# A change to a kernel

A Trainium2 kernel in raw Bass. Each change is traced through the code before it is run; then its result is given, and at the end why.

## The inputs

From the reference program:

~~~python
D_MODEL = 1024
BATCH = 1
SEQ = 512
DEPTH = 2
CHUNK = 64
D_MIX = D_MODEL
GDN_HEADS = 4
GDN_HEAD_DIM = 128
GDN_WIDTH = GDN_HEADS * GDN_HEAD_DIM
GDN_CONV = 4
CONV_WIDTH = D_MIX - GDN_WIDTH
CONV_KERNEL = 31
D_FF = 2816
NORM_EPS = 1e-6
Q0 = 0
K0 = Q0 + GDN_WIDTH
V0 = K0 + GDN_WIDTH
Z0 = V0 + GDN_WIDTH
A0 = Z0 + GDN_WIDTH
B0 = A0 + GDN_HEADS
G0 = B0 + GDN_HEADS
IN_COLS = G0 + 2 * CONV_WIDTH
kernel_name = "hybrid_gdn_conformer_conv_macaron"
_drawn_inputs = setup_inputs
def setup_inputs(seed: int = 0) -> dict:
    key = jax.random.key(seed)
    ks = jax.random.split(key, 24)
    L, D = DEPTH, D_MODEL
    nrm = lambda k, s, fan: jax.random.normal(k, s, jnp.float32) * (fan ** -0.5)
    gain = lambda k, s: 1.0 + 0.05 * jax.random.normal(k, s, jnp.float32)
    dt = jnp.exp(jax.random.uniform(ks[9], (L, GDN_HEADS), jnp.float32, math.log(1e-3), math.log(1e-1)))
    return {
        "x": jax.random.normal(ks[0], (BATCH, SEQ, D), jnp.float32),
        "ffn1_norm_pre": gain(ks[1], (L, D)),
        "ffn1_w_in": nrm(ks[2], (L, D, 2 * D_FF), D),
        "ffn1_w_out": nrm(ks[3], (L, D_FF, D), D_FF),
        "ffn1_norm_post": gain(ks[4], (L, D)),
        "mix_norm_pre": gain(ks[5], (L, D)),
        "mix_w_in": nrm(ks[6], (L, D, IN_COLS), D),
        "gdn_conv_w": nrm(ks[7], (L, GDN_CONV, 3 * GDN_WIDTH), GDN_CONV),
        "gdn_a_log": jnp.log(jax.random.uniform(ks[8], (L, GDN_HEADS), jnp.float32, 1.0, 16.0)),
        "gdn_dt_bias": dt + jnp.log(-jnp.expm1(-dt)),
        "gdn_out_norm": gain(ks[10], (L, GDN_HEAD_DIM)),
        "cm_dw_w": nrm(ks[11], (L, CONV_KERNEL, CONV_WIDTH), CONV_KERNEL),
        "cm_dw_b": 0.02 * jax.random.normal(ks[12], (L, CONV_WIDTH), jnp.float32),
        "cm_ln_g": gain(ks[13], (L, CONV_WIDTH)),
        "cm_ln_b": 0.02 * jax.random.normal(ks[14], (L, CONV_WIDTH), jnp.float32),
        "mix_w_out": nrm(ks[15], (L, D_MIX, D), D_MIX),
        "mix_norm_post": gain(ks[16], (L, D)),
        "ffn2_norm_pre": gain(ks[17], (L, D)),
        "ffn2_w_in": nrm(ks[18], (L, D, 2 * D_FF), D),
        "ffn2_w_out": nrm(ks[19], (L, D_FF, D), D_FF),
        "ffn2_norm_post": gain(ks[20], (L, D)),
        "block_norm": gain(ks[21], (L, D)),
    }
def setup_inputs(seed=0):
    import zlib
    import numpy as np
    out = dict(_drawn_inputs(seed))
    spreads = {}
    factors = {'cm_ln_b': 3.093}
    for name, (base, spread) in spreads.items():
        noise = np.random.default_rng([zlib.crc32(name.encode()), seed]).standard_normal(out[name].shape)
        drawn = base * np.exp(spread * noise) if base else spread * noise
        out[name] = __import__('jax').numpy.asarray(drawn.astype(out[name].dtype))
    for name, factor in factors.items():
        out[name] = (out[name] * factor).astype(out[name].dtype)
    return out
~~~

## The kernel

This version passes the check below. Parts that the changes do not touch are left out, as marked.

~~~python
from contextlib import ExitStack
import concourse.bass as bass
from concourse import mybir
F32 = mybir.dt.float32
F32R = mybir.dt.float32r
BF16 = mybir.dt.bfloat16
ALU = mybir.AluOpType
ACT = mybir.ActivationFunctionType
AX_X = mybir.AxisListType.X
P = 128
SLOTS = 4
EPS = 1e-6
class Steps:
    def __init__(self, eng, sem):
        self.eng, self.sem, self.n = eng, sem, 0
# ... lines 16 to 23 left out
def trunk_kernel(nc, x, ffn1_norm_pre, ffn1_w_in, ffn1_w_out, ffn1_norm_post, mix_norm_pre, mix_w_in,
# ... lines 25 to 27 left out
    L, D = ffn1_norm_pre.shape
    T = x.shape[1]
# ... lines 30 to 34 left out
    CW = cm_dw_w.shape[2]
    KD = D // P
    KF = FF // P
    NC = T // P
    CT = CW // P
# ... lines 40 to 43 left out
    OUT_PARTS = [(0, 8), (8, 7), (15, 7)]
    FFN_U = IN_U + len(OUT_PARTS) * KD
    MIX_IN_U = 2 * CT + 4 * H
    MIX_U = MIX_IN_U + KD
    UNITS = 2 * FFN_U + MIX_U
    UBASE = [0, FFN_U + MIX_U]
# ... lines 50 to 57 left out
    GAINS = [ffn1_norm_pre, ffn1_norm_post, mix_norm_pre, mix_norm_post, ffn2_norm_pre, ffn2_norm_post,
             block_norm]
    G_F1PRE, G_F1POST, G_MPRE, G_MPOST, G_F2PRE, G_F2POST, G_BLOCK = range(0, 7 * KD, KD)
    C_QKV = 7 * KD
    C_DWB = C_QKV + GTAPS * 3 * H
    C_LNG, C_LNB, C_OUT = C_DWB + CT, C_DWB + 2 * CT, C_DWB + 3 * CT
# ... lines 64 to 66 left out
    NCONST = ROWS_A + ROWS_B
# ... lines 68 to 83 left out
    xt = at("xt", [P, KD, T], F32, o_x)
    xh = at("xh", [P, KD, T], F32R, o_xh)
    xl = at("xl", [P, KD, T], F32R, o_xl)
    yg = at("yg", [P, KD, T], F32, o_xh)
    raw = at("raw", [P, SLOTS, 8, P], F32, o_raw)
    wh = at("wh", [P, SLOTS, 8, P], F32R, o_wh)
    wl = at("wl", [P, SLOTS, 8, P], F32R, o_wl)
# ... lines 91 to 101 left out
    xin = at("xin", [P, NC, D], F32, o_h)
# ... lines 103 to 163 left out
    ident = const("ident", [P, P])
    ones = const("ones", [P, P])
# ... lines 166 to 172 left out
    call = const("call", [P, L, NCONST])
# ... lines 174 to 181 left out
    warm = const("warm", [P, 1])
    rmix = const("rmix", [P, NC])
    eps = const("eps", [P, 1])
# ... lines 185 to 188 left out
    crows = at("crows", [P, L, 2, P], F32, o_h + NC * D * 4)
    assert base + co[0] <= nc.sbuf_usable_end, (base + co[0], nc.sbuf_usable_end)
    ctx = ExitStack()
    with ctx:
        def psum(name, shape):
            return ctx.enter_context(nc.psum_tensor(name, shape, F32))
        res = psum("res", [P, 4, T])
        sb = psum("sb", [P, 2, T])
        stat, bc = sb[:, 0, :], sb[:, 1, :]
        pq = psum("pq", [P, 2, T])
        turned = [pq[:, 0, :], pq[:, 1, :], bc[:, :], stat[:, :]]
        def sem(name):
            return ctx.enter_context(nc.semaphore(name))
        raw_full = [sem(f"raw_full{i}") for i in range(SLOTS)]
# ... lines 203 to 209 stand in the diff
        S_CC = 4 * L
        s_xturn, s_cturn, s_negA = sem("s_xturn"), sem("s_cturn"), sem("s_negA")
        x_turned, upd_ready = sem("x_turned"), sem("upd_ready")
        x_ready, xh_ready, xs_ready = sem("x_ready"), sem("xh_ready"), sem("xs_ready")
        xsq_ready, ysq_ready, xsum, ysum = sem("xsq_ready"), sem("ysq_ready"), sem("xsum"), sem("ysum")
        block_ready = sem("block_ready")
        ssq_full, root_ready, col_ready, bc_full = sem("ssq_full"), sem("root_ready"), sem("col_ready"), sem("bc_full")
        rs_ready = sem("rs_ready")
        gate_scaled, pair_free, silu_done, h_ready = sem("gate_scaled"), sem("pair_free"), sem("silu_done"), sem("h_ready")
        y_done = sem("y_done")
        ylast_sq = sem("ylast_sq")
# ... lines 221 to 256 left out
        NXR = 3 * KD
# ... lines 258 to 264 left out
        def in_bank(b):
            return res[:, b, :] if b < 4 else pq[:, b - 4, :]
        first_bank = [[0, 2, 0] if l % 2 == 0 else [2, 0, 0] for l in range(L)]
        assert L <= 2
        def unit_bank(r, stage, l):
            return r if r in (4, 5) else (first_bank[l][stage] + (r if r < 4 else r - 6)) % 4
        Z_U = 2 * CT + 3 * H
        def head_bank(h, l):
            return unit_bank(Z_U - H + h, 1, l)
        def turn_bank(k, g, l):
            return in_bank(head_bank(2 * g, l)) if k == 0 else res[:, 2 * g, :]
        def z_bank(n):
            return bc[:, :] if n == 0 else res[:, n % 2, :]
        def key_bank(h):
# ... lines 279 to 284 stand in the diff
        def row_banks(c):
            return (pq[:], sb[:], res[:, 2:4, :], res[:, 0:2, :])[c]
        def one_row(banks):
            return banks.rearrange("p b t -> p (b t)")
        assert first_bank[L - 1][2] == 0
        ffn_w = [(ffn1_w_in, ffn1_w_out), (ffn2_w_in, ffn2_w_out)]
        block = ctx.enter_context(nc.Block())
        def load_constants(eng, l, rows_sem, heads_sem):
            rows = [(0, G_ * KD, g[l].rearrange("(r p) -> r p", p=P)) for G_, g in enumerate(GAINS)]
            rows += [(0, C_QKV, gdn_conv_w[l].rearrange("k (r p) -> (k r) p", p=P)),
                     (0, C_DWB, cm_dw_b[l].rearrange("(r p) -> r p", p=P)),
                     (0, C_LNG, cm_ln_g[l].rearrange("(r p) -> r p", p=P)),
# ... lines 297 to 303 stand in the diff
            eng.dma_start(wabr[:, l, :, :],
# ... lines 305 to 312 stand in the diff
            for l in range(L):
# ... lines 314 to 328 stand in the diff
                        two_pairs(i)
                    if f == 1 and l == L - 1:
                        for k in range(KF):
                            sp.wait_ge(lo_full, l * UNITS + UBASE[f] + IN_U + k + 1)
                            sp.dma_start(raw[:, k % SLOTS, :, :].rearrange("p a b -> p (a b)"),
                                         ffn2_w_out[l, k * P:(k + 1) * P, :]).then_inc(raw_full[k % SLOTS], 16)
                            if k == KF // 2:
                                sp.wait_ge(h_ready, L * NP)
                                for n, g in enumerate((ffn2_norm_post, block_norm)):
                                    sp.dma_start(grow[:, n, :], g[l:l + 1, :].broadcast_to([P, D])).then_inc(s_gain, 16)
                        return
                    with sp.Fori(0, KD // 4) as i:
                        for q in range(4):
                            for part, (k0, nk) in enumerate(OUT_PARTS):
                                n = q * 3 + part
# ... lines 344 to 348 left out
                for r in range(MIX_U):
                    if r < 2 * CT:
                        col = G0 + (r // 2) * P + (r % 2) * CW
                    else:
                        h, which = (r - 2 * CT) % H, (r - 2 * CT) // H
                        col = ((K0, V0, 0, Z0)[which] if r < MIX_IN_U else 0) + h * P
                    if r < MIX_IN_U:
                        src = w_mix[l, :, :, col:col + P]
                    else:
                        src = w_mo[l, :, :, (r - MIX_IN_U) * P:(r - MIX_IN_U + 1) * P]
                    if r - SLOTS in ADDED:
                        sp.wait_ge(added[r % SLOTS], 16 * added_count(r - SLOTS, l))
                        sp.dma_start(raw[:, r % SLOTS, :, :], src).then_inc(raw_full[r % SLOTS], 16)
# ... lines 362 to 364 left out
            for c in range(NC):
                for half in range(2):
                    cols = slice(half * T, (half + 1) * T)
                    sp.wait_ge(row_out_ready, 2 * c + half + 1)
                    sp.dma_start(out[0, c * P:(c + 1) * P, cols], xin[:, c, cols]).then_inc(s_out, 16)
            sp.wait_ge(s_out, 16 * NC * 2)
        @block.gpsimd
        def _(pool):
            pool.memset(ident[:], 0.0).then_inc(s_seed, 1)
            pool.memset(ones[:], 1.0).then_inc(s_seed, 1)
            pool.memset(eps[:], EPS).then_inc(s_seed, 1)
            pool.memset(pmask[:], 1.0).then_inc(s_seed, 1)
            pool.wait_ge(s_seed, 4)
            pool.affine_select(out=ident[:], in_=ident[:], compare_op=ALU.not_equal, fill=1.0, base=0,
                               pattern=[[-1, P]], channel_multiplier=1).then_inc(s_mask, 1)
            pool.affine_select(out=upper[:], in_=ones[:], compare_op=ALU.is_ge, fill=0.0, base=0,
                               pattern=[[1, P]], channel_multiplier=-1).then_inc(s_mask, 1)
            pool.affine_select(out=lowst[:], in_=ones[:], compare_op=ALU.is_ge, fill=0.0, base=-1,
                               pattern=[[-1, P]], channel_multiplier=1).then_inc(s_mask, 1)
            for n, s in enumerate(LEVELS[1:]):
                v = pmask[:, n, :].rearrange("p (b e) -> p b e", e=s)
                pool.affine_select(out=v, in_=v, compare_op=ALU.is_ge, fill=0.0, base=0,
                                   pattern=[[-s, P // s], [0, s]], channel_multiplier=1).then_inc(s_mask, 1)
                pool.wait_ge(s_mask, 4 + 2 * n)
                pool.affine_select(out=v, in_=v, compare_op=ALU.is_ge, fill=0.0, base=s - 1,
                                   pattern=[[s, P // s], [0, s]], channel_multiplier=-1).then_inc(s_mask, 1)
            pool.memset(never[:], 0.0).then_inc(s_seed, 1)
            pool.memset(identb[:], 0.0).then_inc(s_seed, 1)
            pool.memset(fold[:], 0.0).then_inc(s_seed, 1)
            pool.wait_ge(s_seed, 7)
            pool.affine_select(out=never[:], in_=never[:], compare_op=ALU.is_ge, fill=-32768.0, base=0,
                               pattern=[[1, P]], channel_multiplier=-1).then_inc(s_mask, 1)
            pool.affine_select(out=identb[:], in_=identb[:], compare_op=ALU.not_equal, fill=1.0, base=0,
                               pattern=[[-1, P]], channel_multiplier=1).then_inc(s_mask, 1)
            pool.affine_select(out=fold[:], in_=fold[:], compare_op=ALU.not_equal, fill=1.0, base=0,
                               pattern=[[-1, 2 * H]], channel_multiplier=1).then_inc(s_mask, 1)
            pool.wait_ge(s_mask, 3 + 2 * 6 + 3)
            pool.affine_select(out=fold[:], in_=fold[:], compare_op=ALU.not_equal, fill=1.0, base=-2 * H,
                               pattern=[[-1, 2 * H]], channel_multiplier=1).then_inc(s_mask, 1)
            for l in range(L):
                for n, r in enumerate(ADDED):
                    pool.wait_ge(minus_hi, l * len(ADDED) + n + 1)
                    pool.dma_start(wl[:, r % SLOTS, :, :].bitcast(F32), raw[:, r % SLOTS, :, :],
                                   accum_op=ALU.add).then_inc(added[r % SLOTS], 16)
# ... lines 409 to 429 stand in the diff
                return pe.matmul(bank, wl[:, slot, j, :], hi, start=False, stop=last)
            def token_sums(src, at0=0, first=True, last=True, chunks=range(NC)):
                for c in chunks:
                    mm = pe.matmul(stat[:, at0 + c:at0 + c + 1], src[:, c * P:(c + 1) * P], ones[:, 0:1],
                                   start=first and c == 0, stop=last, skip_group_check=True)
# ... lines 435 to 443 left out
            def y_sums(stage, l):
                pe.wait_ge(ysum, l * NYQ + (stage + 1) * (KD - 2))
                token_sums(acc[:], last=False)
                for part, chunks in enumerate(HALVES):
                    pe.wait_ge(ylast_sq, (3 * l + stage) * 2 + part + 1)
# ... lines 449 to 457 stand in the diff
                return mm
            def spread(q, l):
                pe.wait_ge(col_ready, rows_before(l, q) + 1)
                if q == 1 and l == 0:
                    pe.wait_ge(s_cc, S_CC)
                spread_column(rmix if q == 2 else rcol).then_inc(bc_full, 1)
                if q % 2:
                    idle_products(9)
            def spread_block(l):
                pe.wait_ge(rs_ready, l * 3 + 1)
                pe.wait_ge(col_ready, rows_before(l, 0) + 2)
                spread_column(rblk).then_inc(bc_full, 1)
            def first_units(u0, stage, stat_q, l):
# ... lines 471 to 479 stand in the diff
                for k in range(KD if stage or l else 0):
                    pe.wait_ge(xh_ready, l * NXS + stage * KD + k + 1)
                    for n in range(3):
                        if k == 0:
                            pe.wait_ge(lo_full, l * UNITS + (u0 + n + 1 + SLOTS))
                        pe.matmul(banks[n], wh[:, n, k, :], xh[:, k, :], start=k == 0, stop=False)
                        pe.matmul(banks[n], wl[:, n, k, :], xh[:, k, :], start=False, stop=False)
                    pe.wait_ge(xs_ready, l * NXS + stage * KD + k + 1)
                    for n in range(3):
                        mm = pe.matmul(banks[n], wh[:, n, k, :], xl[:, k, :], start=False, stop=k == KD - 1)
                        if k == KD - 1:
# ... lines 491 to 496 stand in the diff
                mm.then_inc(unit_done, 1)
                for n in (4, 5):
                    pe.wait_ge(lo_full, l * UNITS + (u0 + n + 1 + SLOTS))
                    for k in range(KD):
                        if (n, k) == ((4, 6) if two else (4, 1)):
                            x_sums(stage, l)
                        if (n, k) == ((5, 4) if two else (4, 4)):
                            spread(stat_q, l)
                        mm = tile(in_bank(n), n % SLOTS, k, xh[:, k, :], xl[:, k, :], k == 0, k == KD - 1)
                    mm.then_inc(unit_done, 1)
                if two:
# ... lines 508 to 515 stand in the diff
                else:
                    pe.wait_ge(lo_full, l * UNITS + (MBASE + r + 1 + SLOTS))
            def in_unit(n, slot, bank, l, r=None):
                if r is None:
                    pe.wait_ge(lo_full, l * UNITS + n + (1 + SLOTS))
                else:
                    weights(r, l)
                for k in range(KD):
                    mm = tile(in_bank(bank), slot, k, xh[:, k, :], xl[:, k, :], k == 0, k == KD - 1)
                mm.then_inc(unit_done, 1)
            def row_tile(c, k):
                tokens = slice(c * P, (c + 1) * P)
                for j, (h, w) in enumerate(((hh, wh), (hh, wl), (hl, wh))):
                    for half in range(2):
                        mm = pe.matmul(row_banks(c)[:, half, :], h[:, k, tokens],
                                       w[:, k % SLOTS, 4 * half:4 * half + 4, :].rearrange("p a b -> p (a b)"),
                                       start=k == 0 and j == 0, stop=k == KF - 1 and j == 2)
                return mm
            def turn_row(c, banks):
                for k in range(KD):
                    mm = pe.transpose(one_row(banks)[:, k * P:(k + 1) * P], xt[:, k, c * P:(c + 1) * P], ident[:])
                mm.then_inc(xrow_turned, 1)
            def rows_out(u1):
                at0 = (L - 1) * UNITS + u1 + SLOTS
                for k in range(KF - HELD):
                    pe.wait_ge(lo_full, at0 + k + 1)
                    pe.wait_ge(h_ready, (L - 1) * NP + KF + k + 1)
                    for c in range(NC):
                        if k == 0 and c >= 2:
                            pe.wait_ge(pair_free, (L - 1) * NP + 2 * KF - 3 + c)
                        mm = row_tile(c, k)
                    mm.then_inc(unit_done, 1)
                for c in range(NC):
                    for k in range(KF - HELD, KF):
                        if c == 0:
                            pe.wait_ge(lo_full, at0 + k + 1)
                            pe.wait_ge(h_ready, (L - 1) * NP + KF + k + 1)
# ... lines 553 to 564 left out
            def ffn(f, l):
                stage, u0 = 2 * f, UBASE[f]
# ... lines 567 to 580 left out
                with pe.Fori(0, KD // 4) as i:
                    for q in range(4):
# ... lines 583 to 585 left out
                        for part, (k0, nk) in enumerate(OUT_PARTS):
                            n = 3 * q + part
                            pe.wait_ge(lo_full, l * UNITS + i * 12 + (u0 + IN_U + n + 1 + SLOTS))
# ... lines 589 to 597 left out
            for l in range(L):
# ... lines 599 to 640 left out
                def decays(h):
                    bank = turned[h]
# ... lines 643 to 690 left out
                def turn_tile(i):
# ... lines 692 to 700 left out
                    bank, src, full = (bc[:, :], vT, vt_full) if i < H else (key_bank(h), kT, kt_full)
# ... lines 702 to 894 left out
        def _(act):
            def high(n, slot, nk, l):
                act.wait_ge(raw_full[slot], l * (16 * PER_SLOT) + _slot_count(n, slot))
                act.wait_ge(unit_done, l * UNITS + n + 1)
                act.activation(wh[:, slot, 0:nk, :], raw[:, slot, 0:nk, :], ACT.Copy).then_inc(hi_full, 1)
            def mixer_high(r, l):
                high(MBASE + r, r % SLOTS, 8, l)
                if r in ADDED:
                    act.activation(wl[:, r % SLOTS, :, :], raw[:, r % SLOTS, :, :], ACT.Copy,
                                   scale=-1.0).then_inc(minus_hi, 1)
            def _slot_count(n, slot):
                return (n - slot) * (16 // SLOTS) + 16
            def root(q, l, part=0):
# ... lines 908 to 926 stand in the diff
                        high(u0 + SLOTS, 0, 8, l)
                    if k > 2:
                        act.wait_ge(xsum, xsum_before(l, stage) + (k - 2) * (2 if two else 1))
                    act.activation(sqr[:, k % 2, :] if k else acc[:], xt[:, k, :], ACT.Square).then_inc(xsq_ready, 1)
                    if two:
                        g = call[:, l - 1, G_BLOCK + k:G_BLOCK + k + 1]
                        act.activation(sqb[:, k % 2, :] if k else accb[:], xt[:, k, :], ACT.Square,
                                       scale=g).then_inc(xsq_ready, 1)
            def row_out(q, n, l):
                act.wait_ge(bc_full, rows_before(l, q) + 1)
                act.activation(rs[:], bc[:, :], ACT.Copy).then_inc(rs_ready, 1)
            def y_square(bank, m, stage, l):
                if m > 2:
                    act.wait_ge(ysum, l * NYQ + (stage * (KD - 2) + m - 2))
                act.activation(sqr[:, m % 2, :] if m else acc[:], res[:, bank, :], ACT.Square).then_inc(ysq_ready, 1)
            def y_scaled(bank, m, gain, l):
                act.activation(yg[:, m, :], res[:, bank, :], ACT.Copy,
                               scale=call[:, l, gain + m:gain + m + 1]).then_inc(y_done, 1)
            def y_last(gain, stage, q, l):
                bank = y_bank(KD - 1, stage, l)
                act.wait_ge(ysum, l * NYQ + (stage * (KD - 2) + KD - 3))
                for part in range(2):
                    half = slice(part * (T // 2), (part + 1) * (T // 2))
                    act.activation(sqr[:, (KD - 1) % 2, half], res[:, bank, half], ACT.Square).then_inc(ylast_sq, 1)
                root(q, l)
                y_scaled(y_bank(KD - 1, stage, l), KD - 1, gain, l)
            def ffn(f, l):
                stage, u0 = 2 * f, UBASE[f]
                if f == 0:
                    if l == 1:
                        act.wait_ge(s_one, L - 1)
# ... lines 958 to 963 left out
                if f == 0 and l > 0:
                    act.wait_ge(block_ready, l)
                    act.activation(rsq[:], sblk[:], ACT.Sqrt, bias=eps[:, 0:1], scale=1.0 / D).then_inc(root_ready, 1)
# ... lines 967 to 979 left out
                part = [n for _, n in OUT_PARTS]
                last = f == 1 and l == L - 1
                pair(KF - 2, 0, (8, 8) if last else (part[0], part[1]))
                pair(KF - 1, 1, (8, 8) if last else (part[2], part[0]))
                act.activation(warm[:], eps[:], ACT.Sqrt)
                if last:
                    for k in range(SLOTS, KF):
                        high(u0 + IN_U + k, k % SLOTS, 8, l)
                    return
                if f == 0 and l == 0:
                    act.wait_ge(s_cc, S_CC)
                gain = [G_F1POST, G_F2POST][f]
                for m in range(KD):
                    for part in range(3):
                        v = 3 * m + part + 4
                        if v < 3 * KD:
                            high(u0 + IN_U + v, v % SLOTS, OUT_PARTS[v % 3][1], l)
                        elif v < 3 * KD + 3:
                            high(u0 + IN_U + v, v % SLOTS, 8, l)
                    act.wait_ge(unit_done, l * UNITS + (u0 + IN_U + 3 * m + 3 + SLOTS))
                    if m < KD - 1:
                        y_square(y_bank(m, stage, l), m, stage, l)
                        y_scaled(y_bank(m, stage, l), m, gain, l)
# ... lines 1003 to 1019 stand in the diff
                high(MBASE + 1 + SLOTS, 1, 8, l)
                root(2, l)
                high(MBASE + 2 + SLOTS, 2, 8, l)
                row_out(2, 1, l)
                def activate(n):
# ... lines 1025 to 1030 left out
                def softplus():
                    act.wait_ge(s_heads if l == 0 else s_heads2, 16 * 3 * max(l, 1))
# ... lines 1033 to 1056 left out
                for r in range(Z_U):
# ... lines 1058 to 1067 left out
                    if n < H:
                        act.activation(Um[:, n], ident[:].unsqueeze(1).broadcast_to([P, NC, P]),
                                       ACT.Copy).then_inc(ui_ready, 1)
                    if n <= 2 * H:
                        mixer_high(r + SLOTS, l)
                    if n == 0:
                        act.wait_ge(abT_full, l + 1)
                        act.wait_ge(mix_free, l * MIX_IN_U + 2 * CT + 1)
                        act.activation(abT[:], bc[0:4 * H, :], ACT.Copy).then_inc(abT_ready, 1)
# ... lines 1077 to 1081 left out
                    if n == 7:
                        act.wait_ge(sums_out, l + 1)
                        act.activation(gt["ss"][:, 0:16], sums[:, 32:48], ACT.Sqrt,
                                       bias=eps[:, 0:1]).then_inc(l2_root, 1)
# ... lines 1086 to 1100 left out
                def turned_tile(i):
# ... lines 1102 to 1107 left out
                    bank, dst, factor = (key_bank(h), kdec, "kd") if i >= H else (bc, vb, "ss")
                    for c in range(NC):
                        n = h * NC + c
                        ins = act.activation(dst[:, h, c, :], bank[:, c * P:(c + 1) * P], ACT.Copy,
                                             scale=gt[factor][:, n:n + 1])
# ... lines 1113 to 1190 left out
                def keys_out(c):
                    act.wait_ge(wy_full, l * (NC - 1) + c)
                    act.activation(Wy[:, :, c, :], bc[:, :].rearrange("p (h t) -> p h t", h=H), ACT.Copy,
                                   scale=-1.0).then_inc(wy_ready, 1)
# ... lines 1195 to 1221 left out
                act.activation(gt["orr"][:, 0:16], gt["oss"][:, 16:32], ACT.Sqrt).then_inc(oroot, 1)
# ... lines 1223 to 1244 left out
                act.activation(rsq[:], stat[:, 0:NC], ACT.Sqrt, bias=eps[:, 0:1],
                               scale=1.0 / CW).then_inc(uroot, 1)
                for t in range(CT):
                    act.wait_ge(un_ready, l * CT + t + 1)
                    act.activation(u[:, t, :], u[:, t, :], ACT.Silu, bias=call[:, l, C_LNB + t:C_LNB + t + 1],
                                   scale=call[:, l, C_LNG + t:C_LNG + t + 1]).then_inc(us_ready, 1)
                    act.wait_ge(us_ready, l * CT + t + 1)
                    act.activation(hic[:, t, :], u[:, t, :], ACT.Copy).then_inc(uh_ready, 1)
# ... lines 1253 to 1264 left out
            def row_root(c):
                act.wait_ge(rows_done, c + 1)
                for half in range(2):
                    if half:
                        act.wait_ge(rows_gained, 2 * c + 1)
                    act.activation(spare[:, half * T:(half + 1) * T], row_banks(c)[:, half, :], ACT.Square,
                                   accum_out=yss[:, c, half:half + 1]).then_inc(rows_sq, 1)
                act.wait_ge(rows_sq, 2 * c + 2)
                act.wait_ge(rows_part, c + 1)
                act.activation(yroot[:, c:c + 1], yss[:, c, 1:2], ACT.Sqrt, bias=ypart[:, c:c + 1],
                               scale=4.0 / D).then_inc(rows_root, 1)
            def block_root(c, n):
# ... lines 1277 to 1279 left out
                act.activation(xroot[:, c:c + 1], xss[:, c:c + 1], ACT.Sqrt, bias=eps[:, 0:1],
                               scale=1.0 / D).then_inc(xrow_root, 1)
# ... lines 1282 to 1286 left out
            block_root(2, 3)
            row_root(3)
            block_root(3, 4)
        @block.vector
        def _(dve):
# ... lines 1292 to 1323 stand in the diff
            def block_rows(l):
                dve.wait_ge(root_ready, rows_before(l, 0) + 1)
                st.link(dve.reciprocal(rblk[:], rsq[:]))
                st.link(dve.tensor_tensor(sblk[:], stat[:, NC:2 * NC], rblk[:], ALU.mult))
                dve.tensor_tensor(sblk[:], sblk[:], rblk[:], ALU.mult).then_inc(block_ready, 1)
# ... lines 1329 to 1331 left out
            def weight_low(n, slot, nk, l):
                dve.wait_ge(hi_full, l * UNITS + n + 1)
                dve.tensor_tensor(wl[:, slot, 0:nk, :], raw[:, slot, 0:nk, :],
                                  wh[:, slot, 0:nk, :].bitcast(F32), ALU.subtract).then_inc(lo_full, 1)
# ... lines 1336 to 1342 left out
            def low(k, stage, gain, l):
                dve.wait_ge(xh_ready, l * NXS + stage * KD + k + 1)
                dve.scalar_tensor_tensor(xl[:, k, :], xt[:, k, :], gain[:, k:k + 1],
                                         xh[:, k, :].bitcast(F32), ALU.mult, ALU.subtract).then_inc(xs_ready, 1)
            def x_sum(stage, u0, l):
                two = stage == 0 and l > 0
                for k in range(1, KD):
                    if k == (3 if two else KD - 1):
                        weight_low(u0 + SLOTS, 0, 8, l)
                    for b, (sums, squares) in enumerate(((acc, sqr), (accb, sqb))[:1 + two]):
                        at0 = xsq_before(l, stage)
                        dve.wait_ge(xsq_ready, at0 + (2 * k + b + 1 if two else k + 1))
# ... lines 1355 to 1357 left out
            def update(k, stage, l):
                n = stage * KD + k
                if k > 1:
                    dve.wait_ge(x_ready, l * NXR + (n - 1))
                if k == KD - 1:
                    dve.wait_ge(y_done, YB + l * NY + n + 1)
# ... lines 1364 to 1391 stand in the diff
                                         ALU.mult, ALU.mult)
            def ffn(f, l):
                u0 = UBASE[f]
                weight_low(u0 + 1 + SLOTS, 1, 8, l)
                if f == 0 and l > 0:
# ... lines 1397 to 1399 left out
                weight_low(u0 + 2 + SLOTS, 2, 8, l)
                def pair(p, odd, r, sizes=(8, 8), ahead=0):
                    dve.sem_clear(pair_step)
                    ps = Steps(dve, pair_step)
                    n = p * 2 + (u0 + SLOTS)
                    dve.wait_ge(unit_done, l * UNITS + n + 1)
                    dve.tensor_tensor(gs[:, odd, :], in_bank(unit_bank(r, 2 * f, l)), rs[:], ALU.mult).then_inc(gate_scaled, 1)
                    if ahead < 1:
                        weight_low(n, 2 * odd, sizes[0], l)
                    dve.wait_ge(unit_done, l * UNITS + n + 2)
                    dve.tensor_tensor(us[:, odd, :], in_bank(unit_bank(r + 1, 2 * f, l)), rs[:], ALU.mult).then_inc(pair_free, 1)
# ... lines 1411 to 1414 left out
                    dve.tensor_tensor(hl[:, p, :], hf[:], hh[:, p, :].bitcast(F32), ALU.subtract).then_inc(h_ready, 1)
# ... lines 1416 to 1421 left out
                if f == 0 and l == 0:
                    dve.wait_ge(s_mask, 3 + 2 * 6)
# ... lines 1424 to 1428 left out
                part = [n for _, n in OUT_PARTS]
# ... lines 1430 to 1436 left out
                if f == 0:
                    dve.wait_ge(s_heads if l == 0 else s_heads2, 16 * 3 * max(l, 1))
                    dve.tensor_copy(wab[:, :, 0:2 * H], wabr[:, l]).then_inc(wab_ready, 1)
                    dve.wait_ge(wab_ready, l * 2 + 1)
                    dve.tensor_tensor(wab[:, :, 2 * H:4 * H], wabr[:, l], wab[:, :, 0:2 * H].bitcast(F32),
                                      ALU.subtract).then_inc(wab_ready, 1)
# ... lines 1443 to 1455 left out
            for l in range(L):
# ... lines 1457 to 1468 left out
                def conv_taps(n, tiles=CT):
                    for _ in range(n):
# ... lines 1471 to 1477 left out
                        src = glu[:, t, k:k + T]
# ... lines 1479 to 1518 left out
                def unit_out(r, dst):
                    dve.wait_ge(unit_done, l * UNITS + (MBASE + r + 1 + SLOTS))
                    bank = z_bank(r - Z_U) if r >= Z_U else in_bank(unit_bank(r, 1, l))
# ... lines 1522 to 1544 left out
                def qkv_tap(n, k):
                    which = (1, 2, 0)[n // H]
# ... lines 1547 to 1768 left out
            def row_gained(c):
                dve.wait_ge(rows_done, c + 1)
                for half in (1, 0):
# ... lines 1772 to 1775 left out
                    cols = slice(half * T, (half + 1) * T)
# ... lines 1777 to 1789 left out
            def row_scaled(c, n):
# ... lines 1791 to 1794 left out
                for half in range(2):
                    cols = slice(half * T, (half + 1) * T)
# ... lines 1797 to 1834 left out
~~~

## The check

Each version is built for the chip and then run in the instruction-level simulator with its race detector on. The run must end, and the outputs must be finite and agree with the reference within bounds. A version can fail by a data race, a semaphore race, a deadlock, NaN or inf, wrong values, a read of memory that it has not written, or a refusal by the build. The simulator fills memory that was never written with NaN and refuses most reads of bytes that still belong to an earlier tile. The race detector takes semaphore waits and drains, with what follows from them, as order. Queue order serves between TensorE's matmuls and transposes, except in the row-tile case below; on another engine it does not order a compute instruction's write after an earlier compute instruction's read, whatever the distance. It also counts as data races, when nothing orders them, two engines on one PSUM bank and 32-partition quadrant, reads included; two matmuls from different row tiles of one tiling mode into one bank and quadrant; and two Pool instructions in which different Q7 cores both read or both write the same 16 partitions, the cores being counted from each operand's start partition. A wait on an engine's compute instruction covers its earlier compute instructions. Most reads of SBUF or PSUM bytes last written under another tensor's name are refused, padding included.

## Change 1, to the kernel above

~~~diff
--- before.py
+++ after.py
@@ -203,7 +203,9 @@
         added = [sem(f"added{i}") for i in range(SLOTS)]
         minus_hi = sem("minus_hi")
         hi_full, lo_full, unit_done = sem("hi_full"), sem("lo_full"), sem("unit_done")
-        s_load, s_rows, s_heads = sem("s_load"), sem("s_rows"), sem("s_heads")
+        s_load, s_rows, s_heads = [sem("s_load0"), sem("s_load1")], sem("s_rows"), sem("s_heads")
+        s_first, s_fturn, s_fgain = sem("s_first"), sem("s_fturn"), sem("s_fgain")
+        x_kept, half_hi, half_lo = sem("x_kept"), sem("half_hi"), sem("half_lo")
         s_mask, s_seed, s_cc = sem("s_mask"), sem("s_seed"), sem("s_cc")
         s_rows2, s_heads2 = sem("s_rows2"), sem("s_heads2")
         s_one, x_turned_b = sem("s_one"), sem("x_turned_b")
@@ -279,6 +281,8 @@
             return bc[:, :] if h % 2 else res[:, 1 + h, :]
         def y_bank(m, stage, l):
             return m % 4 if stage == 1 else (first_bank[l][stage] + 2 + m) % 4
+        def x_bank(k):
+            return res[:, k - 3, :] if 4 <= k < 7 else (pq[:, 0, :], pq[:, 1, :], stat, bc)[k % 7]
         def pre_gain(l):
             return gpre[:, l, :] if l else call[:, 0, G_F1PRE:G_F1PRE + KD]
         HELD = 4
@@ -297,7 +301,7 @@
                      (0, C_LNB, cm_ln_b[l].rearrange("(r p) -> r p", p=P)),
                      (0, C_OUT, gdn_out_norm[l].rearrange("(r p) -> r p", p=P)),
                      (1, 0, cm_dw_w[l].rearrange("k (r p) -> (k r) p", p=P))]
-            for which, r0, src in rows:
+            for which, r0, src in rows[1 if l == 0 else 0:]:
                 eng.dma_start(crows[r0:r0 + src.shape[0], l, which, :], src).then_inc(rows_sem, 16)
             eng.dma_start(hcall[:, l, 0, :], gdn_a_log[l:l + 1, :].broadcast_to([P, H])).then_inc(heads_sem, 16)
             eng.dma_start(hcall[:, l, 1, :], gdn_dt_bias[l:l + 1, :].broadcast_to([P, H])).then_inc(heads_sem, 16)
@@ -305,8 +309,11 @@
                          mix_w_in[l].rearrange("(k p) c -> p k c", p=P)[:, :, A0:G0]).then_inc(heads_sem, 16)
         @block.sync
         def _(sp):
-            for c in range(NC):
-                sp.dma_start(xin[:, c, :], x[0, c * P:(c + 1) * P, :]).then_inc(s_load, 16)
+            def load_x(half):
+                cols = slice(half * T, (half + 1) * T)
+                for c in range(NC):
+                    sp.dma_start(xin[:, c, cols], x[0, c * P:(c + 1) * P, cols]).then_inc(s_load[half], 16)
+            load_x(0)
             def load(n, slot, src, l):
                 sp.wait_ge(lo_full, l * UNITS + n + 1)
                 sp.dma_start(raw[:, slot, 0:src.shape[1], :], src).then_inc(raw_full[slot], 16)
@@ -314,15 +321,18 @@
                 def ffn(f):
                     w_in = ffn_w[f][0].rearrange("l (k p) c -> l p k c", p=P)
                     w_out = ffn_w[f][1].rearrange("l (k p) c -> l p k c", p=P)
-                    def two_pairs(i):
+                    def two_pairs(i, between=None):
                         for q in range(2):
                             for half in range(2):
+                                if between and (q, half) == (0, 1):
+                                    between()
                                 col = i * (2 * P) + (q * P + half * FF)
                                 load(i * 4 + (UBASE[f] + 2 * q + half), 2 * q + half,
                                      w_in[l, :, :, bass.ds(col, P)], l)
                     first = f == 0 and l == 0
                     if first:
-                        two_pairs(0)
+                        two_pairs(0, lambda: load_x(1))
+                        load_constants(sp, 0, s_rows, s_heads)
                         for later in range(1, L):
                             load_constants(sp, later, s_rows2, s_heads2)
                     with sp.Fori(int(first), KF // 2) as i:
@@ -409,21 +419,32 @@
         @block.tensor
         def _(pe):
             pe.sem_inc(unit_done, SLOTS)
+            pe.wait_ge(s_mask, 1)
+            def idle_products(n):
+                for _ in range(n):
+                    pe.matmul(in_bank(4)[:, 0:P], ident[:], ones[:], start=True, stop=True)
+            idle_products(14)
+            pe.wait_ge(s_first, 16)
+            pe.transpose(res[:, 0, 0:KD], crows[0:KD, 0, 0, :], ident[0:KD, 0:KD]).then_inc(s_fturn, 1)
             pe.wait_ge(s_mask, 3)
-            pe.wait_ge(s_load, 16 * NC)
-            def turn_constants(l, bank):
-                pe.wait_ge(s_rows if l == 0 else s_rows2, 16 * 13 * max(l, 1))
+            def turn_constants(l):
+                bank = bc[:, l * 2 * P:]
+                pe.wait_ge(s_rows if l == 0 else s_rows2, 16 * (13 * l if l else 12))
                 for which, n in ((0, ROWS_A), (1, ROWS_B)):
                     pe.transpose(bank[:, which * P:which * P + n], crows[0:n, l, which, :],
                                  ident[0:n, 0:n]).then_inc(s_cturn, 1)
-            for k in range(KD):
+            def turn_x(k):
+                if k == 0:
+                    pe.wait_ge(s_load[0], 16 * NC)
                 if k == 4:
-                    turn_constants(0, pq[:, 0, :])
-                if k >= 4:
-                    pe.wait_ge(x_turned_b if k % 2 else x_turned, (k - 4) // 2 + 1)
+                    pe.wait_ge(s_load[1], 16 * NC)
+                if k == 7:
+                    pe.wait_ge(x_kept, 1)
                 for c in range(NC):
-                    mm = pe.transpose(res[:, k % 4, c * P:(c + 1) * P], xin[:, c, k * P:(k + 1) * P], ident[:])
+                    mm = pe.transpose(x_bank(k)[:, c * P:(c + 1) * P], xin[:, c, k * P:(k + 1) * P], ident[:])
                 mm.then_inc(s_xturn, 1)
+            for k in range(4):
+                turn_x(k)
             def tile(bank, slot, j, hi, lo, first, last):
                 pe.matmul(bank, wh[:, slot, j, :], hi, start=first, stop=False)
                 pe.matmul(bank, wh[:, slot, j, :], lo, start=False, stop=False)
@@ -449,9 +470,6 @@
                     mm = token_sums(sqr[:, (KD - 1) % 2, :], first=False, chunks=chunks)
                 mm.then_inc(ssq_full, 1)
                 idle_products(3)
-            def idle_products(n):
-                for _ in range(n):
-                    pe.matmul(in_bank(4)[:, 0:P], ident[:], ones[:], start=True, stop=True)
             def spread_column(col):
                 for c in range(NC):
                     mm = pe.transpose(bc[:, c * P:(c + 1) * P], col[:, c:c + 1].broadcast_to([P, P]), ident[:])
@@ -471,9 +489,20 @@
                 banks = [in_bank(unit_bank(n, stage, l)) for n in range(4)]
                 if stage == 0 and l == 0:
                     for n in range(3):
-                        pe.wait_ge(lo_full, u0 + n + 1 + SLOTS)
+                        if n:
+                            pe.wait_ge(lo_full, u0 + n + 1 + SLOTS)
+                            pe.wait_ge(x_kept, 1 + n)
                         for k in range(KD):
                             if n == 0:
+                                if k == 0:
+                                    pe.wait_ge(half_lo, 1)
+                                if k == 2:
+                                    turn_x(4)
+                                    turn_x(5)
+                                    turn_x(6)
+                                if k == 4:
+                                    turn_x(7)
+                                    pe.wait_ge(lo_full, u0 + n + 1 + SLOTS)
                                 pe.wait_ge(xs_ready, k + 1)
                             mm = tile(banks[n], n, k, xh[:, k, :], xl[:, k, :], k == 0, k == KD - 1)
                         mm.then_inc(unit_done, 1)
@@ -491,6 +520,8 @@
                             mm.then_inc(unit_done, 1)
                 pe.wait_ge(y_done, YB + (3 * l + stage) * KD)
                 pe.wait_ge(lo_full, l * UNITS + (u0 + 3 + 1 + SLOTS))
+                if stage == 0 and l == 0:
+                    pe.wait_ge(x_kept, KD)
                 two = stage == 0 and l > 0
                 for k in range(KD):
                     mm = tile(banks[3], 3, k, xh[:, k, :], xl[:, k, :], k == 0, k == KD - 1)
@@ -508,8 +539,8 @@
                     spread_block(l)
                 if stage == 0 and l == 0:
                     pe.wait_ge(rs_ready, 1)
-                    for later in range(1, L):
-                        turn_constants(later, bc[:, (later - 1) * 2 * P:])
+                    for each in range(L):
+                        turn_constants(each)
             def weights(r, l):
                 if r in ADDED:
                     pe.wait_ge(added[r % SLOTS], 16 * added_count(r, l))
@@ -908,19 +939,11 @@
                 act.wait_ge(ssq_full, 6 * l + q + 1)
                 act.activation(rsq[:], stat[:, 0:NC], ACT.Sqrt, bias=eps[:, 0:1], scale=1.0 / D).then_inc(root_ready, 1)
             def inputs(stage, gain, u0, l):
-                for k in range(KD):
-                    if stage == 0 and l == 0:
-                        if k == 0:
-                            act.wait_ge(s_cc, 1)
-                        if k == 4:
-                            high(1, 1, 8, l)
-                        act.wait_ge(x_turned_b if k % 2 else x_turned, k // 2 + 1)
-                    else:
-                        act.wait_ge(x_ready, l * NXR + ((stage - 1) * KD + k + 1))
+                if stage == 0 and l == 0:
+                    first_inputs(gain)
+                for k in range(KD if stage or l else 0):
+                    act.wait_ge(x_ready, l * NXR + ((stage - 1) * KD + k + 1))
                     act.activation(xh[:, k, :], xt[:, k, :], ACT.Copy, scale=gain[:, k:k + 1]).then_inc(xh_ready, 1)
-                if stage == 0 and l == 0:
-                    high(2, 2, 8, l)
-                    high(3, 3, 8, l)
                 two = stage == 0 and l > 0
                 for k in range(KD):
                     if k == (2 if two else KD - 2):
@@ -1003,17 +1026,34 @@
                     else:
                         y_last(gain, stage, [1, 5][f], l)
                 high(u0 + FFN_U + 3, 3, 8, l)
-            load_constants(act, 0, s_rows, s_heads)
+            act.dma_start(crows[0:KD, 0, 0, :], ffn1_norm_pre[0].rearrange("(r p) -> r p", p=P)).then_inc(s_first, 16)
             act.sem_inc(y_done, YB)
-            act.wait_ge(s_mask, 3)
-            def odd_tile(k):
-                act.wait_ge(s_xturn, k + 1)
-                act.activation(xt[:, k, :], res[:, k % 4, :], ACT.Copy).then_inc(x_turned_b, 1)
-            odd_tile(1)
-            odd_tile(3)
-            high(0, 0, 8, 0)
-            odd_tile(5)
-            odd_tile(7)
+            act.wait_ge(s_seed, 4)
+            act.activation(warm[:], eps[:], ACT.Sqrt)
+            def first_half(part):
+                act.wait_ge(raw_full[0], 16)
+                ks = slice(4 * part, 4 * part + 4)
+                act.activation(wh[:, 0, ks, :], raw[:, 0, ks, :], ACT.Copy).then_inc(hi_full if part else half_hi, 1)
+            def keep(k):
+                act.wait_ge(xs_ready, k + 1)
+                act.activation(xt[:, k, :], x_bank(k), ACT.Copy).then_inc(x_kept, 1)
+            def first_inputs(gain):
+                first_half(0)
+                act.wait_ge(s_fgain, 1)
+                for k in range(KD):
+                    if k == 2:
+                        first_half(1)
+                    act.wait_ge(s_xturn, k + 1)
+                    act.activation(xh[:, k, :], x_bank(k), ACT.Copy, scale=gain[:, k:k + 1]).then_inc(xh_ready, 1)
+                act.wait_ge(x_kept, 1)
+                high(1, 1, 8, 0)
+                keep(4)
+                keep(5)
+                keep(6)
+                high(2, 2, 8, 0)
+                for k in (7, 1, 2, 3):
+                    keep(k)
+                high(3, 3, 8, 0)
             for l in range(L):
                 ffn(0, l)
                 inputs(1, call[:, l, G_MPRE:G_MPRE + KD], MBASE, l)
@@ -1292,32 +1332,28 @@
             st = Steps(dve, dve_step)
             dve.sem_inc(lo_full, SLOTS)
             dve.wait_ge(s_seed, 4)
-            def even_tile(k):
-                dve.wait_ge(s_xturn, k + 1)
-                dve.tensor_copy(xt[:, k, :], res[:, k % 4, :]).then_inc(x_turned, 1)
             def constants(l, which, bank):
                 n, at0 = ((ROWS_A, 0), (ROWS_B, ROWS_A))[which]
-                dve.wait_ge(s_cturn, 2 * l + 2)
-                dve.tensor_copy(call[:, l, at0:at0 + n], bank[:, which * P:which * P + n]).then_inc(s_cc, 1)
+                skip = KD if (l, which) == (0, 0) else 0
+                dve.wait_ge(s_cturn, 2 * L)
+                dve.tensor_copy(call[:, l, at0 + skip:at0 + n],
+                                bank[:, which * P + skip:which * P + n]).then_inc(s_cc, 1)
             def half_gains(l):
                 dve.wait_ge(s_cc, 4 * l + 2)
                 for g in (G_F1POST, G_F2POST):
                     dve.tensor_scalar(call[:, l, g:g + KD], call[:, l, g:g + KD], 0.5, None,
                                       ALU.mult).then_inc(s_cc, 1)
             def later_constants():
-                for l in range(1, L):
+                for l in range(L):
                     for which in range(2):
-                        constants(l, which, bc[:, (l - 1) * 2 * P:])
+                        constants(l, which, bc[:, l * 2 * P:])
                     half_gains(l)
                 dve.wait_ge(s_cc, S_CC)
                 for l in range(1, L):
                     dve.tensor_tensor(gpre[:, l, :], call[:, l, G_F1PRE:G_F1PRE + KD],
                                       call[:, l - 1, G_BLOCK:G_BLOCK + KD], ALU.mult).then_inc(s_one, 1)
-            even_tile(0)
-            even_tile(2)
-            constants(0, 0, pq[:, 0, :])
-            even_tile(4)
-            even_tile(6)
+            dve.wait_ge(s_fturn, 1)
+            dve.tensor_copy(call[:, 0, G_F1PRE:G_F1PRE + KD], res[:, 0, 0:KD]).then_inc(s_fgain, 1)
             def row(q, l, col):
                 dve.wait_ge(root_ready, rows_before(l, q) + 1)
                 dve.reciprocal(col[:], rsq[:]).then_inc(col_ready, 1)
@@ -1364,28 +1400,36 @@
                 dve.tensor_tensor(upd[:, k % 2, :], yg[:, k, :], bc[:, :], ALU.mult).then_inc(upd_ready, 1)
                 dve.wait_ge(upd_ready, l * NXR + n + 1)
                 dve.tensor_tensor(xt[:, k, :], xt[:, k, :], upd[:, k % 2, :], ALU.add).then_inc(x_ready, 1)
+            def first_half(part):
+                ks = slice(4 * part, 4 * part + 4)
+                dve.wait_ge(hi_full if part else half_hi, 1)
+                dve.tensor_tensor(wl[:, 0, ks, :], raw[:, 0, ks, :], wh[:, 0, ks, :].bitcast(F32),
+                                  ALU.subtract).then_inc(lo_full if part else half_lo, 1)
+            def first_inputs(gain):
+                first_half(0)
+                dve.wait_ge(s_fgain, 1)
+                for k in range(KD):
+                    if k == 2:
+                        first_half(1)
+                    dve.wait_ge(xh_ready, k + 1)
+                    dve.scalar_tensor_tensor(xl[:, k, :], x_bank(k), gain[:, k:k + 1], xh[:, k, :].bitcast(F32),
+                                             ALU.mult, ALU.subtract).then_inc(xs_ready, 1)
+                    if k == 2:
+                        dve.tensor_copy(xt[:, 0, :], x_bank(0)).then_inc(x_kept, 1)
+                weight_low(1, 1, 8, 0)
+                weight_low(2, 2, 8, 0)
             def stage_inputs(stage, gain, u0, l):
                 if stage or l:
                     before, bl = (stage - 1, l) if stage else (2, l - 1)
                     dve.wait_ge(bc_full, rows_before(bl, 2 * before + 1) + 1)
-                for k in range(KD + 1):
-                    if k < KD and (stage or l):
-                        update(k, before, bl)
-                    if k == 0 and not (stage or l):
-                        weight_low(0, 0, 8, l)
-                        dve.wait_ge(s_cc, 1)
-                        dve.wait_ge(x_turned, KD // 2)
-                        dve.wait_ge(x_turned_b, KD // 2)
-                    if k == 5 and not (stage or l):
-                        weight_low(1, 1, 8, l)
-                    if k >= 1:
-                        low(k - 1, stage, gain, l)
-                if not (stage or l):
-                    weight_low(2, 2, 8, l)
+                    for k in range(KD + 1):
+                        if k < KD:
+                            update(k, before, bl)
+                        if k >= 1:
+                            low(k - 1, stage, gain, l)
+                else:
+                    first_inputs(gain)
                 weight_low(u0 + 3, 3, 8, l)
-                if not (stage or l):
-                    constants(0, 1, pq[:, 0, :])
-                    half_gains(0)
                 x_sum(stage, u0, l)
             def block_scale(k, l):
                 dve.scalar_tensor_tensor(xt[:, k, :], xt[:, k, :], call[:, l - 1, G_BLOCK + k:G_BLOCK + k + 1], bc[:, :],
~~~

### Trace

1. Hunks in order.
   - Semaphores: `s_load` becomes a pair. New are `s_first`, `s_fturn`, `s_fgain`, `x_kept`, `half_hi`, `half_lo`.
   - `x_bank(k)`: 0 pq0, 1 pq1, 2 stat, 3 bc, 4..6 res1..res3, 7 pq0.
   - `load_constants` skips its first row for layer 0 and moves to SP. x loads in two column halves.
   - PE: 14 idle products, a gain transpose into res0, `turn_x` split up, and `turn_constants` for both layers late in bc.
   - `first_units`: half-weight waits, turns 4..7 interleaved, `x_kept` waits.
   - ACT: `first_inputs`, `first_half`, `keep`, and an early gain DMA.
   - DVE: gain copy, `first_half`, `first_inputs`, constants for both layers. The `x_turned` and `x_turned_b` waits disappear.

2. Constants count. The list holds 7 gains, conv, three CT-sized rows, out norm and dw, so 13. Layer 0 sends 12 on `s_rows`, and PE waits 16*12. Layer 1 waits 16*13 on `s_rows2`. The missing row comes by ACT into `crows[0:KD, 0, 0, :]` on `s_first`, waited for with 16. Later, `skip = KD` leaves its already copied columns alone. The counts agree.

3. Late constants. All four transposes raise `s_cturn` to 4 = 2*L. DVE waits for 4, then `s_cc` goes 2, 4 for layer 0, and `half_gains(1)` waits 6. The total is 8 = `S_CC`. The bc slices are 0..255 and 256..511, within 512 columns. PE writes them after `rs_ready` 1, as layer 1's were before.

4. x loads. Columns 0..511 serve turns 0..3 under `s_load[0]` at 64, and columns 512..1023 serve turns 4..7 under `s_load[1]` at 64. SP issues the second half after unit 0's weights. Loads 0..3 wait for `lo_full` 1..4, met by `dve.sem_inc(lo_full, SLOTS)`. No stall there.

5. Does res0 get overwritten while DVE reads the gain? PE's first tile waits `half_lo` 1, and DVE raises that after the gain copy. A wait on an engine's compute instruction covers its earlier compute instructions, so the question closes. The idle products write pq0 before turn 0, both on PE. They read `ident` and `ones` after `s_mask` 1, whose instruction followed `s_seed` 4.

6. Half weights. ACT part 0 raises `half_hi`, and DVE part 0 raises `half_lo`. PE uses k=0..3 of slot 0 on these. Part 1 raises `hi_full` to 1 and `lo_full` to 5. PE waits for 5 at k=4, exactly `u0 + 0 + 1 + 4`.

7. Bank reuse. At k=4 PE runs `turn_x(7)` into pq0 after `x_kept` 1. DVE raises that with its copy of tile 0, after xl(2). ACT's xh(0) read precedes through `xh_ready`. ACT's keeps begin only after `act.wait_ge(x_kept, 1)`, so the first increment is DVE's alone and the two incrementing engines are ordered. Keep(4) makes 2, keep(5) 3, keep(6) 4, then 7, 1, 2, 3 make 8. Unit 1 (res1) waits 2, unit 2 (res2) waits 3, unit 3 (res3) waits 8. Units 4 and 5 in pq, and the sums in stat and bc, follow that wait. Each keep waits `xs_ready` k+1, so DVE is out of that bank.

8. Deadlock? PE reaches turns 4..6 needing only `xs_ready` 2 and the second load. ACT xh(4) needs `s_xturn` 5. Turn 7 needs DVE's k=2, which needs `xh_ready` 3 and `hi_full` 1, and ACT supplies both before tile 4. Unit 1 needs `lo_full` 6, from ACT `high(1)` and DVE `weight_low(1)`. `high(3)` follows the keeps and PE unit 3 waits for both. No cycle.

9. Removed waits. The old DVE waited on its own `x_turned` before reading xt, and ACT waited `x_turned_b` before reading its own odd tiles. DVE now reads PSUM instead. The squares on ACT still read SBUF: `act.activation(sqr[:, k % 2, :] if k else acc[:], xt[:, k, :], ACT.Square)`. What orders them?
   - k=0: xt[:,0] is DVE's, covered by ACT's wait for `x_kept` 1.
   - k=1: xt[:,1] is written by ACT's `keep(1)`, raising `x_kept` to 6. After it ACT issues `keep(2)` (wait `xs_ready` 3), `keep(3)` (wait `xs_ready` 4), `high(3)` (waits `raw_full[3]` 16 and `unit_done` 4), square 0, then square 1.

10. Could one of those waits imply that keep(1) finished? `xs_ready` comes from DVE, which does not wait for keep(1). `raw_full[3]` comes from an SP load gated by the initial `lo_full` 4. `unit_done` 4 is PE's initial `sem_inc`. None follows `x_kept` 6. Only PE waits for 8. The branch `if k > 2` adds no wait at k=1 or 2.

11. From k=3 on, `xsum` 1 follows `xsq_ready` 2, which covers the earlier ACT writes, so those reads are ordered. The exposed ones are xt[:,1] and xt[:,2]. The Trainium skill's VectorE page reports stale same-engine reads after writes without a semaphore, including a ScalarE accumulator used as the next scale. It also says that one intervening DVE op removed the effect. Several ACT instructions lie between here, so stale values are unlikely, but queue order is not an order for the race detector.

12. The remaining accesses hold. hh writes over xin come after unit completions that follow turn 7 on PE. crows is read by the late transposes before later pairs, as layer 1's rows were. `warm` and `eps` follow `s_seed` 4.

13. Weighing: counts, banks and progress close. One hole stands on every schedule: ACT's squares of tiles 1 and 2 read what ACT's keeps wrote, with no wait on `x_kept` between. The forecast is a data race report on xt. The doubt is whether the detector lets queue order serve a read after a write several instructions back.

Verdict before the run: it fails with a data race (chance of passing: 39 in 100).

### Result

The version failed with a data race.

~~~text
RaceCondition: Single-core race (core 0)
READ(xt_49) without proper synchronization with prior op WRITE(xt_49) which is Activation instruction #19, but this READ is only synchronized with Activation instructions through #12.
Prior Instruction I-7522 : ACT Activation wait:S[xs_ready]>=2 out=[dt.float32@xt_49_set+512:[[4096, 128], [1, 512]]] in=[dt.float32@pq_set+512:[[1024, 128], [1, 512]], 0, 1, 0] func=ActivationFunctionType.Copy  update:S[x_kept]++1
Current Instruction I-7531 : ACT Activation out=[dt.float32@sqr_63_set+512:[[1024, 128], [1, 512]]] in=[dt.float32@xt_49_set+512:[[4096, 128], [1, 512]], 0, 1, 0] func=ActivationFunctionType.Square  update:S[xsq_ready]++1
~~~

## Trying a fix

Step 9 names this fault: I-7522, waiting for `xs_ready` 2, is `keep(1)`, and I-7531 is the square at k=1. The #12, seven back from #19, is tile 7's `xh` copy, known through `keep(7)`. Step 11's tile 2 needs the same missing wait, for `x_kept` 7 at least.

~~~diff
--- before.py
+++ after.py
@@ -1055,4 +1055,5 @@
                     keep(k)
                 high(3, 3, 8, 0)
+                act.wait_ge(x_kept, KD)
             for l in range(L):
                 ffn(0, l)
~~~

DVE adds 1 to `x_kept` and the seven keeps add 7, so the wait for `KD` = 8 covers every copy into `xt` before any square. It stands after `high(3, 3, 8, 0)`, and no keep depends on a later ACT instruction, so it adds no cycle. Nothing raises `x_kept` afterwards. The remaining risk is a second fault hidden behind the first, in the moved constants or the reused banks; their counts and orders hold as printed. Chance of passing: 86 in 100.

The patched version passed the check.

The patched version passed, which confirms the missing wait; it was not run on a chip. Waiting for all eight increments cures both exposed tiles, though only tile 1's pair was ever reported. Square 0 needs no more than the earlier wait for 1. The rest of the change stays, and no other printed place needs mending.

## Why change 1 failed

The deciding rule is in the message: a read of an ACT result needs synchronization even on ACT itself. The old kernel had it: ACT waited `x_turned_b if k % 2 else x_turned` before each `xh` read, ahead of the squares.

Harm on a chip is unsettled: four ACT instructions intervene, and the Trainium skill's VectorE page reports stale reads between consecutive instructions, with one intervening DVE op removing them.

The trace in hindsight. The forecast of a failure was right. Steps 9 and 10 decided it: they listed the waits between `keep(1)` and its square and found none implying `x_kept` 6. Step 11 limited the gap to tiles 1 and 2. Recounted: `x_kept` runs 1 (DVE), 2 to 4 (tiles 4, 5, 6), 5 (tile 7), 6 to 8 (tiles 1, 2, 3), and `s_cc` ends at 8. Step 12 rested partly on left-out lines for the memory shared by `hh` and `xin`. The result settles the doubt of step 13: queue order did not serve for this read after write, several instructions back.

To carry over. When a change moves the write of a tile or drops the ready wait before its reads, look before the first read for a wait on the write's own semaphore, a wait that implies it, or a drain, even where the engine that reads the tile also wrote it. Tile 1 was ACT's own before the change too.
